# A change to a kernel

A Trainium2 kernel in raw Bass. Each change is traced through the code before it is run; then its result is given, and at the end why.

## The inputs

From the reference program:

~~~python
D_MODEL = 1024
BATCH = 1
SEQ = 256
DEPTH = 2
EPS = 1e-5
HEAD_DIM = 64
SSD_HEADS = 8
SSD_WIDTH = SSD_HEADS * HEAD_DIM
SSD_GROUPS = 2
SSD_STATE = 128
SSD_CHUNK = 128
CONV_K = 4
XBC_WIDTH = SSD_WIDTH + 2 * SSD_GROUPS * SSD_STATE
MOBA_HEADS = 4
MOBA_WIDTH = MOBA_HEADS * HEAD_DIM
MOBA_BLOCK = 256
MOBA_TOPK = 3
MOBA_QBLOCK = 64
SWA_HEADS = 4
SWA_KV_HEADS = 2
SWA_WIDTH = SWA_HEADS * HEAD_DIM
SWA_KV_WIDTH = SWA_KV_HEADS * HEAD_DIM
SWA_WINDOW = 128
SWA_BLOCK = 128
MIX_WIDTH = SSD_WIDTH + MOBA_WIDTH + SWA_WIDTH
N_IN = SSD_WIDTH + XBC_WIDTH + SSD_HEADS + 3 * MOBA_WIDTH + SWA_WIDTH + 2 * SWA_KV_WIDTH
PEER_HEADS = 8
PEER_TOPK = 16
PEER_NKEYS = 128
PEER_EXPERTS = PEER_NKEYS * PEER_NKEYS
PEER_DKEY = 256
PEER_HALF = PEER_DKEY // 2
PEER_CHUNK = 128
NSA_HEADS = 8
NSA_HEAD_DIM = 64
NSA_KV_HEADS = 2
NSA_GROUP = NSA_HEADS // NSA_KV_HEADS
NSA_WIDTH = NSA_HEADS * NSA_HEAD_DIM
KV_WIDTH = NSA_KV_HEADS * NSA_HEAD_DIM
CMP_LEN = 32
CMP_STRIDE = 16
def setup_inputs(seed=0):
    out = dict(first_inputs(seed))
    for name, value in second_inputs(seed + 1).items():
        if name != "x":
            out[name + "_2"] = value
    return out
def setup_inputs(seed=0):
    import zlib
    import numpy as np
    out = dict(_drawn_inputs(seed))
    spreads = {}
    factors = {'norm2_g': 2.884,
     'conv_b': 4.935,
     'ssd_norm_g': 3.953,
     'moba_norm_g': 4.514,
     'swa_sinks': 3.444,
     'swa_norm_g': 4.372,
     'ffn1_pre_g_2': 2.911,
     'ffn1_post_g_2': 3.714,
     'nsa_out_g_2': 3.427,
     'ret_gn_g_2': 6.096,
     'mix_post_g_2': 3.098,
     'xa_pre_g_2': 3.483,
     'xa_post_g_2': 3.343,
     'ffn2_pre_g_2': 5.3,
     'ffn2_post_g_2': 7.359}
    for name, (base, spread) in spreads.items():
        noise = np.random.default_rng([zlib.crc32(name.encode()), seed]).standard_normal(out[name].shape)
        drawn = base * np.exp(spread * noise) if base else spread * noise
        out[name] = __import__('jax').numpy.asarray(drawn.astype(out[name].dtype))
    for name, factor in factors.items():
        out[name] = (out[name] * factor).astype(out[name].dtype)
    return out
~~~

## The kernel

This version passes the check below. Parts that the changes do not touch are left out, as marked.

~~~python
from contextlib import ExitStack
import concourse.bass as bass
import numpy as np
from concourse import mybir
F32 = mybir.dt.float32
F32R = mybir.dt.float32r
BF16 = mybir.dt.bfloat16
U32 = mybir.dt.uint32
ALU = mybir.AluOpType
ACT = mybir.ActivationFunctionType
AX = mybir.AxisListType
P = 128
DEPTH = 2
D = 1024
T = 256
TT = T // P
KC = D // P
NBLK = 512
# ... lines 19 to 44 left out
NORMS_1 = (2 * DEPTH - 1) * TT
# ... lines 46 to 51 left out
R2 = dict(zip(["f1", "mix", "xa", "f2", "nsa", "ret", "end"], np.cumsum([0, D, D, D, D, 512, 512]).tolist()))
# ... lines 53 to 67 left out
    def fill(self, name, n, bank=None, times=1, parts=0, of=None, last=None, start=0):
# ... lines 69 to 86 left out
def plan_first(before=None):
# ... lines 88 to 198 left out
class At:
# ... lines 200 to 202 left out
        self.ps, self.ring = ps, ring
    def bank(self, name, i=0):
        return self.ps[:, self.plan.fills[name, i][0], :]
# ... lines 206 to 211 left out
    def filled(self, name, i=0, it=0):
        if (name, i) in self.plan.last_part:
            return self.part(self.plan, self.l, *self.plan.last_part[name, i]).done()
        b, _, n = self.plan.fills[name, i]
        return self.bf[b], self.l * self.plan.fill_count[b] + it + (self.plan.fill_base[b] + n + 1)
# ... lines 217 to 221 left out
    def empty_sem(self, name, i=0):
        return self.be[self.plan.fills[name, i][0]]
# ... lines 224 to 258 left out
        return self.sems["parts_done"], self._count(0)
# ... lines 260 to 262 left out
        return self.sems["parts_done"], self._count(SPLIT)
# ... lines 264 to 269 left out
def two_mixers_and_peer_then_nsa_retention_memory(nc, a, out, gates_dram, mem_dram, ada_dram):
# ... lines 271 to 274 left out
    with ctx:
        def sb(name, n, dt=F32):
            return ctx.enter_context(nc.sbuf_tensor(name, [P, n], dt))
        def sem(name):
            return ctx.enter_context(nc.semaphore(name))
# ... lines 280 to 286 left out
        mod = sb("mod", 6 * D)
# ... lines 288 to 292 left out
        hT = ctx.enter_context(nc.sbuf_tensor("hT", [P, KC, T], F32))
# ... lines 294 to 298 left out
        ps = ctx.enter_context(nc.psum_tensor("ps", [P, 8, NBLK], F32))
# ... lines 300 to 305 left out
        lower_ready, parts_done = sem("lower_ready"), sem("parts_done")
# ... lines 307 to 313 left out
        def S(name):
            if name not in signals:
                signals[name] = sem(name)
            return signals[name]
        def expert_part(l, it, n):
            return Part(it + (firsts[l].turn_base + firsts[l].turns - TURNS), n, piece_sems)
        def part(plan, l, name, i, after=0):
            return Part(l * plan.turns + plan.turn_base, plan.parts[name, i] + after, piece_sems)
# ... lines 322 to 351 left out
        tmpX = view(scr, 2048, 2048, "p (a n) -> p a n", a=TT)
# ... lines 353 to 435 left out
        SS, RR, RS = st[:, 0:8], st[:, 8:16], st[:, 16:24]
        EPS1_COL, EPS2_COL = st[:, 320:321], st[:, 321:322]
        def stat(i, n):
            return st[:, i:i + n]
# ... lines 440 to 445 left out
        def _(sp):
# ... lines 447 to 456 left out
            for (name, i), n in firsts[0].tiles.items():
                sp.sem_inc(S("held"), 1)
# ... lines 459 to 461 left out
            sp.sem_inc(S("held"), 1)
            for l in range(DEPTH):
# ... lines 464 to 493 left out
                def keep_row(tile):
                    sp.wait_ge(*k.emptied("row", 0, tile))
                    for b in range(2):
                        c = tile * NBLK + b * (NBLK // 2)
                        sp.dma_start(ada_dram[0:1, c:c + NBLK // 2], ada_row[b]).then_inc(ada_kept[b], 16)
# ... lines 499 to 525 left out
        def _(g):
            for b in range(8):
                g.sem_inc(banks_emptied[b], 1)
            for s in range(RING):
                g.sem_inc(tiles_used[s], 1)
            g.sem_inc(S("first_done"), 1)
            g.sem_inc(S("second_done"), 1)
            g.sem_inc(lower_ready, RAW)
            g.sem_inc(upper_used, SPLIT)
            g.sem_inc(parts_done, SPLIT)
            for b in range(2):
                g.sem_inc(gates_spilled[b], 16)
# ... lines 538 to 546 left out
        def _(pe):
# ... lines 548 to 552 left out
            def transposes(k, name, src, signal, value, busy=0, banks=range(4)):
                if busy:
                    keep_busy(k, name, busy)
                for t in range(TT):
                    pe.wait_ge(S(signal), value + (t + 1))
                    pe.sem_inc(S("held"), 1)
                    for i in banks:
                        if t == 0:
                            pe.wait_ge(*k.free(name, i))
                        for e in range(2):
                            c = 2 * i + e
                            m = nc.tensor.transpose(k.bank(name, i)[:, (2 * e + t) * P:(2 * e + t + 1) * P],
                                                    src[:, t, c * P:(c + 1) * P], ident)
                        if t == TT - 1:
                            m.then_inc(k.fill_sem(name, i), 1)
            def scaled_transposes(k, name, value, busy=0):
                if busy:
                    keep_busy(k, name, busy)
                for t in range(TT):
                    pe.wait_ge(S("diag"), value + (t + 1))
                    pe.sem_inc(S("held"), 1)
                    for i in range(4):
                        if t == 0:
                            pe.wait_ge(*k.free(name, i))
                        for e in range(2):
                            c = 2 * i + e
                            m = mm(k.bank(name, i)[:, (2 * e + t) * P:(2 * e + t + 1) * P],
                                   x[:, t, c * P:(c + 1) * P], diag[:, t, :], start=True, stop=True,
                                   skip_group_check=True)
                        if t == TT - 1:
                            m.then_inc(k.fill_sem(name, i), 1)
            def wait_for_half(fresh, half, c):
                k, name, signal, value, *turned = fresh
                if half == 0:
                    pe.wait_ge(S(signal), value + ((c // 2 + 2) % 4 if turned else c // 2) + 1)
# ... lines 588 to 667 left out
            def half_by_token(k, l, name, i, src=hT2, fresh=None):
                nb, later = i % 2, i // 2
# ... lines 670 to 672 left out
                for t in range(TT if not later else 0):
                    pe.wait_ge(*k.free(name, 2 * nb + t))
# ... lines 675 to 707 left out
            for l in range(DEPTH):
                k = at(firsts[l], 0)
                for i in range(0 if l else 12):
# ... lines 711 to 716 left out
                    if i == 0:
                        pe.wait_ge(S("mod_bias"), l * 16 + 16)
                        pe.sem_inc(S("held"), 1)
                    mm(k.bank("ada", i), ones[0:1, :], ada_bias[:, i * NBLK:(i + 1) * NBLK], start=False, stop=False)
                    pe.wait_ge(S("ada_acc"), l * 12 + (i + 1))
                    mm(k.bank("ada", i), ones, mod[:, i * NBLK:(i + 1) * NBLK], start=False, stop=True)\
                        .then_inc(k.fill_sem("ada", i), 1)
# ... lines 724 to 730 stand in the diff
                    b = k.bank("seg", i)
                    mm(b[:, 0:T], Aseg[:, i % 2, 0:P], tri_ones, start=True, stop=False, skip_group_check=True)
# ... lines 733 to 735 left out
                for i in range(4):
                    parts_by_feature(k, 0, "xbc", i, src=hT1, fresh=(k, "hT", "upper1", l * 12))
# ... lines 738 to 800 left out
                for i in range(SSD_H):
                    pe.wait_ge(S("m_ssd"), l * SSD_H + (i + 1))
                    c = slice(i * HD, (i + 1) * HD)
# ... lines 804 to 807 left out
                for i in range(4):
                    if i % 2 == 0:
# ... lines 810 to 816 stand in the diff
                    pe.wait_ge(*k.emptied("wq", i))
                for i in range(8):
# ... lines 819 to 884 left out
                    mm(k.bank("acc", i)[:, 0:2], zeros, cst[:, 0:2], start=False, stop=True,
                       skip_group_check=True).then_inc(k.fill_sem("acc", i), 1)
# ... lines 887 to 900 stand in the diff
                    for i in range(NSA_H):
                        q0 = HD * (i % 2)
# ... lines 903 to 965 left out
                pe.sem_inc(S("held"), 1)
# ... lines 967 to 1013 left out
                for i in range(4):
                    if i % 2 == 0:
                        signal, banks = ("ret_out", (2, 3)) if i == 0 else ("nsa_out", (0, 1))
# ... lines 1017 to 1054 left out
                parts_by_token(k, l, "xo", 0, 0, fresh=(k, "xO", "upper2", l * 8 + 4))
                parts_by_token(k, l, "xo", 2, 2)
                ffn("f2", 3)
        @block.scalar
        def _(act):
            f = nc.scalar.activation
            def root(tag, value):
                act.wait_ge(S(tag + "_inv_var"), value)
                f(RS, RR, ACT.Sqrt).then_inc(S(tag + "_rstd"), 1)
# ... lines 1064 to 1069 stand in the diff
            def take(k, name, i, dst, func=ACT.Copy, src=None, **kw):
                act.wait_ge(*k.filled(name, i))
                f(dst, k.bank(name, i) if src is None else src, func, **kw).then_inc(k.empty_sem(name, i), 1)
# ... lines 1073 to 1089 left out
            def upper_tokens(k, name, signal, banks=range(4), to=hT_up):
                for i in banks:
                    act.wait_ge(*k.filled(name, i))
                    f(to[:, 2 * i:2 * i + 2, :].rearrange("p c t -> p (c t)"), k.bank(name, i), ACT.Copy)\
                        .then_inc(S(signal), 1)
# ... lines 1095 to 1104 left out
            def mod_back(c0, c1):
                for b in range(2):
                    act.wait_ge(ada_kept[b], 16 * (c1 * D // NBLK))
# ... lines 1108 to 1113 left out
            for l in range(DEPTH):
# ... lines 1115 to 1131 left out
                def ahead(name, first_, n=1):
                    parts_ahead(firsts[l], 0, name, first_, n)
# ... lines 1134 to 1144 left out
                act.sem_inc(S("held"), 1)
# ... lines 1146 to 1183 left out
                root("one", 2 * l + 4)
                ahead("wout", 0)
                upper_tokens(k, "yT", "upper1", (0, 1))
# ... lines 1187 to 1193 stand in the diff
                    ahead("wq", i - 1, 2)
                    take(k, "wq", i, qT[:, 2 * i:2 * i + 2, :])
                for n in range(SPLIT):
# ... lines 1197 to 1199 left out
                def gelu(n, t, u):
# ... lines 1201 to 1203 left out
                    f(gact[t % AHEAD][:, u, :, :], k.bank("U", u), ACT.Gelu).then_inc(k.empty_sem("U", u), 1)
                def gates(i):
                    n = i // 2
                    act.wait_ge(gates_spilled[n % 2], l * (16 * GROUPS // 4) + (16 * (n // 2) + 16))
                    for j in range(2):
                        act.wait_ge(*k.filled("G", j, i))
                        f(gates_out[n % 2][:, :, 8 * (i % 2) + 4 * j:8 * (i % 2) + 4 * j + 4],
                          k.bank("G", j).rearrange("p (t i) -> p i t", t=4), ACT.Copy)\
                            .then_inc(k.empty_sem("G", j), 1)
                def ada_take(tile):
                    act.wait_ge(*k.filled("row", 0, tile))
                    act.sem_inc(S("held"), 1)
# ... lines 1216 to 1219 left out
                    m.then_inc(k.empty_sem("row"), 1)
                for n, (layer, t, u) in enumerate(expert_order()):
# ... lines 1222 to 1245 left out
                    if n == 2 * AHEAD:
                        act.wait_ge(S("chosen"), l + 1)
                        if l + 1 < DEPTH:
                            col1_in(1)
                        else:
# ... lines 1251 to 1260 stand in the diff
            act.wait_ge(S("fin_in"), 16)
            act.wait_ge(S("col_in"), 16)
            def rows(l, name, n, signal):
                act.dma_start(mod[:, R2[name]:R2[name] + n],
                              a["row2"][bass.ds(l, 1), R2[name]:R2[name] + n].broadcast_to([P, n]))\
                    .then_inc(S(signal), 16)
            for t in range(TT):
                act.wait_ge(S("x_peer"), (DEPTH - 1) * TT + (t + 1))
                square_sum(x[:, t, :], h[:, t, :], t)
                deviation(t, t, EPS1_COL)
            act.wait_ge(S("first_done"), DEPTH + 1)
            rows(0, "f1", 3 * D, "rows_in")
            rows(0, "nsa", D, "rows_in")
# ... lines 1274 to 1279 left out
            with act.Fori(0, DEPTH) as l:
                k = at(second, l)
                def upper_gains(name, g0):
                    for i in range(4):
                        act.wait_ge(*k.filled(name, i))
                        act.sem_inc(S("held"), 1)
# ... lines 1286 to 1289 left out
                def ahead(name, first_, n=1):
                    parts_ahead(second, l, name, first_, n)
                def before(n, t):
                    act.wait_ge(S("x_new"), (l * 4 + n) * TT + (t + 1))
                    square_sum(x[:, t, :], h[:, t, :], 4 + t)
                    deviation(2 + t, 4 + t, EPS2_COL)
                def after(n, name, i, factor):
                    if i == 2:
                        act.wait_ge(S("first_half"), (l * 4 + (n + 1)) * TT)
                        act.sem_inc(S("held"), 1)
                    act.wait_ge(*k.filled(name, i))
                    square_sum(k.bank(name, i), h[:, i % 2, (i // 2) * NBLK:(i // 2 + 1) * NBLK], i)
                    if i >= 2:
                        deviation(i - 2, i, SS[:, 4 + i:5 + i], scale=factor ** -2)
# ... lines 1304 to 1308 left out
                act.sem_inc(S("held"), 1)
                def ffn(name, n):
# ... lines 1311 to 1319 left out
                    for i in range(0, FC, 2):
                        j = i // 2
                        past = n // 3 * (FC // 2) + j
                        def first_halves(dst, part_):
                            for e in range(2):
                                act.wait_ge(*k.filled(name + "gu", 2 * part_ + e))
                                act.sem_inc(S("held"), 1)
# ... lines 1327 to 1332 left out
                        ahead(name + "gu", i + 1)
                        act.wait_ge(S("gate_sum"), l * FC + (past + 1))
# ... lines 1335 to 1344 stand in the diff
                upper_gains("nT", K2["mix"])
                for i in range(2):
# ... lines 1347 to 1354 left out
                for t in range(TT):
                    act.wait_ge(*k.filled("nsv", t))
                    act.sem_inc(S("held"), 1)
                    f(stat(152 + 24 * t, 24), k.bank("nsv", t)[:, 256:280], ACT.Sigmoid)
                for t in range(TT):
                    f(vt2[:, t, 0:256], k.bank("nsv", t)[:, 0:256], ACT.Copy).then_inc(k.empty_sem("nsv", t), 1)
# ... lines 1361 to 1372 left out
                act.wait_ge(*k.filled("hid"))
                f(hidc[0:30, :], k.bank("hid")[0:30, :], ACT.Silu).then_inc(k.empty_sem("hid"), 1)
# ... lines 1375 to 1378 left out
                f(stat(264, 8), stat(256, 8), ACT.Sqrt).then_inc(S("ret_rstd"), 1)
# ... lines 1380 to 1382 left out
                for t in range(TT):
                    take(k, "rg", t, gr[:, t, :], ACT.Silu)
# ... lines 1385 to 1394 stand in the diff
                    if i < TT:
                        before(2, i)
                for i in range(4):
                    if i % 2 == 0:
                        ahead("xv", i, 2)
                    take(k, "xv", i, vx[:, i % 2, (i // 2) * NBLK:(i // 2 + 1) * NBLK])
                    if i == 1:
                        upper_gains("xT", K2["xa"])
# ... lines 1403 to 1405 left out
                for i in range(XH):
# ... lines 1407 to 1410 left out
                              bias=st[:, 272 + j:273 + j], accum_out=st[:, 280 + j:281 + j])
                    m.then_inc(k.empty_sem("xS", i), 1)
# ... lines 1413 to 1422 stand in the diff
                rows(l + 1, "nsa", D, "rows_in")
                ffn("f2", 3)
        @block.vector
        def _(v):
            def mean_squares(parts, n):
                for j, (src, junk) in enumerate(parts):
                    v.tensor_tensor_reduce(out=junk, in0=src, in1=src, scale=1.0 / n[j], scalar=0.0, op0=ALU.mult,
                                           op1=ALU.add, accum_out=SS[:, j:j + 1])
            def rstd(tag, value, eps):
                v.drain()
                v.tensor_scalar(RR, SS, eps, None, ALU.add)
                v.drain()
                v.reciprocal(RR, RR).then_inc(S(tag + "_inv_var"), 1)
                v.wait_ge(S(tag + "_rstd"), value)
            def take(k, name, i, dst, src=None, scale=1.0):
                v.wait_ge(*k.filled(name, i))
                v.tensor_scalar(dst, k.bank(name, i) if src is None else src, scale, None, ALU.mult)\
                    .then_inc(k.empty_sem(name, i), 1)
            def masked_max(k, name, i, bias, dst, heads, top):
                v.wait_ge(*k.filled(name, i))
                v.sem_inc(S("held"), 1)
# ... lines 1444 to 1449 left out
                m.then_inc(k.empty_sem(name, i), 1)
# ... lines 1451 to 1460 left out
            def lower_tokens(k, name, lower_, signal, before, banks=range(4), upper_=hT_up):
                for n, i in enumerate(banks):
                    v.wait_ge(S(signal), before + (n + 1))
                    v.tensor_tensor(lower_[:, 2 * i:2 * i + 2, :].rearrange("p c t -> p (c t)"), k.bank(name, i),
                                    upper_[:, 2 * i:2 * i + 2, :].bitcast(F32).rearrange("p c t -> p (c t)"),
                                    ALU.subtract).then_inc(k.empty_sem(name, i), 1)
# ... lines 1467 to 1473 left out
            for l in range(DEPTH):
# ... lines 1475 to 1477 left out
                def normed(g0, value):
                    mean_squares([(x[:, t, :], h[:, t, :]) for t in range(TT)], [D] * TT)
                    rstd("one", value, EPS1)
                    for t in range(TT):
                        v.scalar_tensor_tensor(out=h[:, t, :], in0=x[:, t, :], scalar=RS[:, t:t + 1],
                                               in1=rowp[:, g0:g0 + D], op0=ALU.mult, op1=ALU.mult)
                    v.drain()
                def modulated(shift, signal):
# ... lines 1486 to 1489 left out
                    for t in range(TT):
                        v.tensor_tensor(h[:, t, :], h[:, t, :], mod[:, shift:shift + D], ALU.add)\
                            .then_inc(S(signal), 1)
                for i in range(0 if l else 12):
                    if i == RING:
                        v.wait_ge(S("par1_in"), 32)
                        v.wait_ge(S("x_in"), 16)
                        v.sem_inc(S("held"), 1)
                        normed(R1["n1"], 1)
                        v.wait_ge(S("mem_in"), 16)
                        mean_squares([(mem[:, t, :], mem_n[:, t, :]) for t in range(TT)], [D] * TT)
                        rstd("one", 2, EPS2)
                        for t in range(TT):
                            v.tensor_scalar(mem_n[:, t, :], mem[:, t, :], RS[:, t:t + 1], None, ALU.mult)\
# ... lines 1504 to 1506 left out
                    acc = mod[:, i * NBLK:(i + 1) * NBLK]
                    v.tensor_scalar(acc, w[:, 0, :], cT[:, 0:1], None, ALU.mult)
                    for c in range(1, ADA_DVE):
                        v.drain()
                        m = v.scalar_tensor_tensor(out=acc, in0=w[:, c, :], scalar=cT[:, c:c + 1], in1=acc,
                                                   op0=ALU.mult, op1=ALU.add)
# ... lines 1513 to 1525 stand in the diff
                    modulated(0, "h1")
                    for i in (0, 2):
# ... lines 1528 to 1530 left out
                else:
                    scaled_and_shifted(mod[:, D:2 * D], mod[:, 0:D], TT, "h1")
                    v.memset(xpad[:, :, 0:3], 0.0).then_inc(S("xpad0"), 1)
                def ahead(name, first_, n=1):
                    parts_ahead(firsts[l], 0, name, first_, n)
                lower_tokens(k, "hT", hT1[1], "upper1", l * 12)
# ... lines 1537 to 1541 left out
                for tap in range(4):
# ... lines 1543 to 1565 left out
                    elif tap == 2:
                        v.wait_ge(S("sp_exp"), l + 1)
                        v.tensor_scalar(y, u, 1.0, None, ALU.add).then_inc(S("sp_one"), 1)
# ... lines 1569 to 1589 left out
                def seg_in(i):
                    if i >= 2:
                        v.wait_ge(*k.filled("seg", i - 2))
# ... lines 1593 to 1613 left out
                for t in range(TT):
                    v.wait_ge(*k.filled("xs", t))
# ... lines 1616 to 1618 left out
                    v.tensor_tensor(xs[:, t, :].rearrange("p (h d) -> p h d", d=HD),
                                    k.bank("xs", t).rearrange("p (h d) -> p h d", d=HD),
                                    column(rowp[:, R1["dsk"]:R1["dsk"] + 8], HD), ALU.mult)\
                        .then_inc(k.empty_sem("xs", t), 1)
                for g_ in range(2):
                    v.wait_ge(*k.filled("cb", g_))
                    v.tensor_tensor(cbm[:, g_, :], k.bank("cb", g_)[:, 0:384], keep, ALU.mult)\
                        .then_inc(k.empty_sem("cb", g_), 1)
# ... lines 1627 to 1652 left out
                for name, c0, rc in (("mO", 512, 232), ("sO", 768, 240)):
                    v.wait_ge(*k.filled(name))
# ... lines 1655 to 1658 left out
                    m.then_inc(k.empty_sem(name), 1)
# ... lines 1660 to 1668 left out
                for t in range(TT):
                    v.wait_ge(*k.filled("y", t))
                    v.tensor_tensor(h[:, t, 0:SSD_W], k.bank("y", t), xs[:, t, :], ALU.add)\
                        .then_inc(k.empty_sem("y", t), 1)
# ... lines 1673 to 1680 left out
                for t in range(TT):
                    v.scalar_tensor_tensor(out=h[:, t, 0:SSD_W], in0=h[:, t, 0:SSD_W], scalar=RS[:, t:t + 1],
# ... lines 1683 to 1687 left out
                gain2 = mod[:, 4 * D:5 * D]
                v.scalar_tensor_tensor(out=gain2, in0=gain2, scalar=1.0, in1=rowp[:, R1["n2"]:R1["n2"] + D],
                                       op0=ALU.add, op1=ALU.mult)
                for nb in range(2):
                    c = slice(nb * NBLK, (nb + 1) * NBLK)
                    for t in range(TT):
# ... lines 1694 to 1701 stand in the diff
                    v.drain()
                scaled_and_shifted(gain2, mod[:, 3 * D:4 * D], 2 * l * TT, "h2")
                ahead("wout", 2)
                lower_tokens(k, "h2T", hT1[1], "upper1", l * 12 + 8)
# ... lines 1706 to 1713 left out
                v.sem_inc(S("held"), 1)
# ... lines 1715 to 1773 left out
                def hot(i):
                    if i >= 2:
                        v.wait_ge(*k.filled("G", 1, i - 2))
# ... lines 1777 to 1796 left out
                def ada_piece(s):
                    tile, i = divmod(s, KC)
                    acc = ada_acc[tile % 2]
                    if i == 0:
                        if tile >= 2:
                            v.wait_ge(*k.filled("row", 0, tile - 2))
                        v.wait_ge(S("ada_bias_in"), 16 * tile + 16)
                        v.sem_inc(S("held"), 1)
# ... lines 1805 to 1812 left out
                for n, (layer, t, u) in enumerate(expert_order()):
# ... lines 1814 to 1826 left out
                    if l + 1 < DEPTH:
# ... lines 1828 to 1832 left out
                        if n == 122:
                            v.wait_ge(S("mod_in"), 32)
                            v.wait_ge(S("par1_in"), 64)
                            v.sem_inc(S("held"), 1)
# ... lines 1837 to 1843 left out
                for t in range(TT):
                    for nb in range(2):
                        i = 2 * t + nb
                        v.wait_ge(*k.filled("acc", i))
                        v.tensor_tensor(tmpX[:, t, nb * NBLK:(nb + 1) * NBLK], k.bank("acc", i),
                                        mod[:, 5 * D + nb * NBLK:5 * D + (nb + 1) * NBLK], ALU.mult)\
                            .then_inc(k.empty_sem("acc", i), 1)
                    v.drain()
                    v.tensor_tensor(x[:, t, :], x[:, t, :], tmpX[:, t, :], ALU.add).then_inc(S("x_peer"), 1)
                v.drain().then_inc(S("first_done"), 1)
            v.wait_ge(S("fin_in"), 16)
            for t in range(TT):
                v.wait_ge(S("deviation"), NORMS_1 + (t + 1))
                v.reciprocal(RS[:, t:t + 1], RR[:, t:t + 1])
                v.drain()
                v.scalar_tensor_tensor(out=x[:, t, :], in0=x[:, t, :], scalar=RS[:, t:t + 1], in1=final_g,
                                       op0=ALU.mult, op1=ALU.mult).then_inc(S("x_new"), 1)
            with v.Fori(0, DEPTH) as l:
                k = at(second, l)
                def ahead(name, first_, n=1):
                    parts_ahead(second, l, name, first_, n)
                def lower_next(name, i):
# ... lines 1866 to 1908 stand in the diff
                def gains(name, g0, value):
                    for i in range(4):
                        v.wait_ge(S("upper_gain"), value + (i + 1))
                        v.sem_inc(S("held"), 1)
                        for c in (2 * i, 2 * i + 1):
                            m = v.scalar_tensor_tensor(out=hT2[1][:, c, :],
                                                       in0=k.bank(name, i)[:, (c % 2) * T:(c % 2 + 1) * T],
                                                       scalar=colp[:, g0 + c:g0 + c + 1],
                                                       in1=hT2[0][:, c, :].bitcast(F32), op0=ALU.mult,
                                                       op1=ALU.subtract)
                        m.then_inc(k.empty_sem(name, i), 1)
                def ffn(name, n):
# ... lines 1921 to 1928 left out
                    def halves_added(dst, i):
                        for e in range(2):
                            if e == 0:
                                v.wait_ge(S("first_halves"), l * (2 * FC) + (n // 3 * FC + i + 1))
                                v.sem_inc(S("held"), 1)
                            d_ = dst[:, e * T:(e + 1) * T]
                            v.tensor_tensor(d_, k.bank(name + "gu", 2 * i + e)[:, T:2 * T], d_, ALU.add)\
                                .then_inc(k.empty_sem(name + "gu", 2 * i + e), 1)
                    for i in range(0, FC, 2):
# ... lines 1938 to 1945 left out
                        v.sem_inc(S("held"), 1)
# ... lines 1947 to 1949 left out
                        v.tensor_tensor(hid2[1][:, i:i + 2, :].rearrange("p c t -> p (c t)"), gate_,
                                        hid2[0][:, i:i + 2, :].bitcast(F32).rearrange("p c t -> p (c t)"),
# ... lines 1952 to 1961 stand in the diff
                lower_next("f1gu", 0)
                v.wait_ge(S("col_in"), l * 16 + 16)
# ... lines 1964 to 1966 left out
                gains("nT", K2["mix"], l * 16 + 4)
                ahead("f1d", 11)
                ahead("nin", 0, 2)
                for s in range(2):
                    i = 2 + s
                    ahead("nin", i)
                    v.wait_ge(*k.filled("nin", i))
                    b = k.bank("nin", i).rearrange("p (g t) -> p g t", g=2)
                    v.tensor_copy(Z[0:HD, 2 * s:2 * s + 2, :], b[0:HD])
                    v.tensor_copy(Z[HD:P, 2 * s:2 * s + 2, 0:T - 1], b[HD:P, :, 1:T]).then_inc(k.empty_sem("nin", i), 1)
# ... lines 1977 to 1992 left out
                def maxima(name, dst, top, signal):
# ... lines 1994 to 1996 left out
                    v.tensor_scalar(stat(top + 16, 16), stat(top, 16), -1.0, None, ALU.mult).then_inc(S(signal), 1)
                sig = stat(152, 48).rearrange("p (a e) -> p a e", e=3)
                fac = stat(200, 48).rearrange("p (b a) -> p b a", b=3)
                def factor(br, total, signal):
                    v.wait_ge(S(signal), l + 1)
# ... lines 2002 to 2005 left out
                def combine(name, br):
                    for t in range(TT):
                        v.wait_ge(*k.filled(name, t))
                        src = k.bank(name, t).rearrange("p (h d) -> p h d", d=HD)
                        fa = column(fac[:, br, t * NSA_H:(t + 1) * NSA_H], HD)
                        if br == 2:
                            dst = onsa[:, t, :].rearrange("p (h d) -> p h d", d=HD)
                            v.tensor_tensor(dst, src, fa, ALU.mult).then_inc(k.empty_sem(name, t), 1)
                        else:
                            v.tensor_tensor(tmpB[:, t, :].rearrange("p (h d) -> p h d", d=HD), src, fa, ALU.mult)\
                                .then_inc(k.empty_sem(name, t), 1)
# ... lines 2017 to 2023 left out
                for i in range(RH):
                    v.wait_ge(*k.filled("rS", i))
                    v.tensor_tensor(rS[i], k.bank("rS", i)[:, 0:384], retm[:, i, :], ALU.mult)\
                        .then_inc(k.empty_sem("rS", i), 1)
# ... lines 2028 to 2034 left out
                for t in range(TT):
                    v.wait_ge(*k.filled("rO", t))
                    v.tensor_copy(ro[:, t, :], k.bank("rO", t)).then_inc(k.empty_sem("rO", t), 1)
# ... lines 2038 to 2059 left out
                v.reciprocal(stat(256, 8), stat(256, 8)).then_inc(S("ret_inv_var"), 1)
                combine("wO", 2)
                v.wait_ge(*k.filled("hidT"))
# ... lines 2063 to 2068 left out
                m.then_inc(k.empty_sem("hidT"), 1)
                v.wait_ge(*k.filled("kc"))
# ... lines 2071 to 2075 left out
                m.then_inc(k.empty_sem("kc"), 1)
# ... lines 2077 to 2079 left out
                v.wait_ge(*k.filled("cS"))
                v.tensor_tensor(cS, k.bank("cS")[:, 0:240], cb3, ALU.add).then_inc(k.empty_sem("cS"), 1)
# ... lines 2082 to 2096 left out
                def maxima(name, top, signal):
# ... lines 2098 to 2100 left out
                    v.tensor_scalar(stat(top + 16, 16), stat(top, 16), -1.0, None, ALU.mult).then_inc(S(signal), 1)
# ... lines 2102 to 2108 left out
                v.wait_ge(*k.filled("cPT"))
                v.tensor_copy(cPT[:, :], k.bank("cPT")).then_inc(k.empty_sem("cPT"), 1)
                ahead("rg", 0, 2)
                v.drain()
                for t in range(TT):
                    v.wait_ge(*k.emptied("rg", t))
                    v.tensor_tensor(h[:, t, 512:D], ro[:, t, :], gr[:, t, :], ALU.mult).then_inc(S("ret_out"), 1)
# ... lines 2116 to 2119 left out
                for t in range(TT):
                    v.scalar_tensor_tensor(out=h[:, t, 0:512], in0=onsa[:, t, :], scalar=RS[:, t:t + 1],
                                           in1=mod[:, R2["nsa"]:R2["nsa"] + 512], op0=ALU.mult, op1=ALU.mult)\
                        .then_inc(S("nsa_out"), 1)
                ahead("nout", 0)
                lower_tokens(k, "oT", hT2[1], "upper2", l * 8 + 2, (0, 1), hT2[0])
                ahead("nout", 1)
# ... lines 2127 to 2131 left out
                for c in range(KC):
                    m = v.scalar_tensor_tensor(out=memT2[1][:, c, :], in0=memnT[:, c, :],
                                               scalar=colp[:, K2["mem"] + c:K2["mem"] + c + 1],
# ... lines 2135 to 2141 stand in the diff
                gains("xT", K2["xa"], l * 16 + 8)
                ahead("xv", 2, 2)
                ahead("xq", 0, 4)
                for i in range(XH):
                    v.wait_ge(*k.filled("xS", i))
# ... lines 2147 to 2151 left out
                for i in range(XH):
                    v.wait_ge(*k.emptied("xS", i))
                    v.reciprocal(stat(288 + 2 * i, 2), stat(280 + 2 * i, 2))
                    v.drain()
                    for t in range(TT):
                        p_ = Px[:, i, t * T:(t + 1) * T]
                        m = v.tensor_scalar(p_, p_, stat(288 + 2 * i + t, 1), None, ALU.mult)
                    m.then_inc(S("xprob"), 1)
# ... lines 2160 to 2165 stand in the diff
                v.drain().then_inc(S("second_done"), 1)
def constants_first():
    i = np.arange(P)
# ... lines 2169 to 2202 left out
def weight_tiles(w, rows=D):
    kk, n = w.shape
    kg, nb = -(-kk // D), -(-n // NBLK)
# ... lines 2206 to 2210 left out
def t_tiles(w):
    kk, n = w.shape
    kg, nb = -(-kk // (4 * P)), -(-n // NBLK)
# ... lines 2214 to 2272 left out
~~~

## The check

Each version is built for the chip and then run in the instruction-level simulator with its race detector on. The run must end, and the outputs must be finite and agree with the reference within bounds. A version can fail by a data race, a semaphore race, a deadlock, NaN or inf, wrong values, a read of memory that it has not written, or a refusal by the build. The simulator fills memory that was never written with NaN and refuses most reads of bytes that still belong to an earlier tile.

## Change 1, to the kernel above

~~~diff
--- before.py
+++ after.py
@@ -724,7 +724,7 @@
                     pe.drain().then_inc(k.used_sem("ada", i), 1)
                 if l == 0:
                     transposes(k, "mT", mem_n, "memn", 0)
-                transposes(k, "hT", h, "h1", l * TT, busy=7 if l else 0)
+                transposes(k, "hT", h, "h1", l * TT, busy=5 if l else 0)
                 def seg(i):
                     pe.wait_ge(S("seg_in"), l * SSD_H + (i + 1))
                     pe.wait_ge(*k.free("seg", i))
@@ -810,7 +810,7 @@
                         signal, banks = ("att_out", (2, 3)) if i == 0 else ("ssd_out", (0, 1))
                         transposes(k, "yT", h, signal, l * TT, banks=banks)
                     half_by_token(k, 0, "wout", i, src=hT1, fresh=(k, "yT", "upper1", l * 12 + 4, True))
-                transposes(k, "h2T", h, "h2", l * TT, busy=4)
+                transposes(k, "h2T", h, "h2", l * TT, busy=2)
                 for i in range(8):
                     parts_by_feature(k, 0, "wq", i, src=hT1, fresh=(k, "h2T", "upper1", l * 12 + 8))
                 for i in range(8):
@@ -887,14 +887,14 @@
             with pe.Fori(0, DEPTH) as l:
                 k = at(second, l)
                 def ffn(f, n):
-                    scaled_transposes(k, f + "T", (l * 4 + n) * TT, busy=5 if n else 8)
+                    scaled_transposes(k, f + "T", (l * 4 + n) * TT, busy=2 if n else 4)
                     for i in range(FC):
                         doubled_by_feature(k, l, f + "gu", i, (k, f + "T", "upper_gain", (l * 4 + n) * 4))
                     for nb in range(2):
                         parts_by_token(k, l, f + "d", 6 * nb, 2 * nb, tiles=6, chunks=FC, src=hid2,
                                        made=l * FC + n // 3 * (FC // 2) if nb == 0 else None)
                 ffn("f1", 0)
-                scaled_transposes(k, "nT", (l * 4 + 1) * TT, busy=6)
+                scaled_transposes(k, "nT", (l * 4 + 1) * TT, busy=3)
                 for i in range(6):
                     parts_by_feature(k, l, "nin", i, fresh=(k, "nT", "upper_gain", (l * 4 + 1) * 4))
                 def all_scores(name, c0):
@@ -1064,6 +1064,8 @@
             def square_sum(src, junk, col):
                 f(junk, src, ACT.Square, scale=float(D) ** -0.5, accum_out=SS[:, col:col + 1])\
                     .then_inc(S("square"), 1)
+            def sqrt_table():
+                f(stat(322, 1), EPS1_COL, ACT.Sqrt)
             def deviation(n, src, bias, scale=1.0):
                 act.drain()
                 f(RR[:, n:n + 1], SS[:, src:src + 1], ACT.Sqrt, bias=bias, scale=scale).then_inc(S("deviation"), 1)
@@ -1187,7 +1189,7 @@
                 ahead("wout", 1, 3)
                 for t in range(TT):
                     act.wait_ge(S("x_mixed"), l * TT + (t + 1))
-                    square_sum(x[:, t, :], h[:, t, :], t)
+                    square_sum(x[:, t, :], tmpX[:, 0, :], t)
                     deviation(t, t, EPS1_COL)
                 upper_tokens(k, "h2T", "upper1")
                 for i in range(1, 8, 2):
@@ -1251,10 +1253,11 @@
                             act.dma_start(final_g, a["final_g"].rearrange("(o n) -> o n", o=1).broadcast_to([P, D]))\
                                 .then_inc(S("fin_in"), 16)
                             act.dma_start(colp[:, 0:K2["end"]], a["col2"][0]).then_inc(S("col_in"), 16)
+                sqrt_table()
                 if l + 1 < DEPTH:
                     for t in range(TT):
                         act.wait_ge(S("x_peer"), l * TT + (t + 1))
-                        square_sum(x[:, t, :], h[:, t, :], t)
+                        square_sum(x[:, t, :], tmpX[:, t, :], t)
                         deviation(t, t, EPS1_COL)
                     act.wait_ge(S("first_done"), l + 2)
                     mod_back(5, 6)
@@ -1335,10 +1338,14 @@
                         act.sem_inc(S("held"), 1)
                         f(sgate[:, j % 2, :], sgate[:, j % 2, :], ACT.Silu).then_inc(S("gate_silu"), 1)
                         first_halves(sup[:, j % 2, :], i + 1)
-                    for i in range(4):
-                        if i % 2 == 0:
-                            ahead(name + "d", 3 * i, 6)
+                    sqrt_table()
+                    ahead(name + "d", 0, 6)
+                    for i in range(2):
                         after(n, name + "d", i, 0.5)
+                    ahead(name + "d", 6, 5)
+                    for i in range(2, 4):
+                        after(n, name + "d", i, 0.5)
+                    ahead(name + "d", 11)
                 ffn("f1", 0)
                 for t in range(TT):
                     before(1, t)
@@ -1385,10 +1392,13 @@
                 upper_tokens(k, "oT", "upper2", (2, 3), to=hT2[0])
                 root("two", l + 1)
                 upper_tokens(k, "oT", "upper2", (0, 1), to=hT2[0])
-                for i in range(4):
-                    if i % 2 == 0:
-                        ahead("nout", i, 2)
+                ahead("nout", 0, 2)
+                for i in range(2):
                     after(1, "nout", i, 1.0)
+                ahead("nout", 2)
+                for i in range(2, 4):
+                    after(1, "nout", i, 1.0)
+                ahead("nout", 3)
                 for i in range(4):
                     ahead("xk", i)
                     take(k, "xk", i, kx[:, 2 * i:2 * i + 2, :])
@@ -1413,10 +1423,14 @@
                 for i in range(XH):
                     take(k, "xPT", i, PTx[:, i, :])
                 upper_tokens(k, "xO", "upper2", to=hT2[0])
-                for i in range(4):
-                    if i % 2 == 0:
-                        ahead("xo", i, 2)
+                sqrt_table()
+                ahead("xo", 0, 2)
+                for i in range(2):
                     after(2, "xo", i, 1.0)
+                ahead("xo", 2)
+                for i in range(2, 4):
+                    after(2, "xo", i, 1.0)
+                ahead("xo", 3)
                 for t in range(TT):
                     before(3, t)
                 rows(l + 1, "f1", 3 * D, "rows_in")
@@ -1513,13 +1527,13 @@
                     m.then_inc(S("ada_acc"), 1)
                 def scaled_and_shifted(gain, shift, value, signal):
                     for t in range(TT):
+                        v.tensor_tensor(h[:, t, :], x[:, t, :], gain, ALU.mult)
+                    for t in range(TT):
                         v.wait_ge(S("deviation"), value + (t + 1))
                         v.reciprocal(RS[:, t:t + 1], RR[:, t:t + 1])
                         v.drain()
-                        v.scalar_tensor_tensor(out=h[:, t, :], in0=x[:, t, :], scalar=RS[:, t:t + 1], in1=gain,
-                                               op0=ALU.mult, op1=ALU.mult)
-                        v.drain()
-                        v.tensor_tensor(h[:, t, :], h[:, t, :], shift, ALU.add).then_inc(S(signal), 1)
+                        v.scalar_tensor_tensor(out=h[:, t, :], in0=h[:, t, :], scalar=RS[:, t:t + 1], in1=shift,
+                                               op0=ALU.mult, op1=ALU.add).then_inc(S(signal), 1)
                 if l == 0:
                     for i in range(12):
                         v.wait_ge(*k.emptied("ada", i))
@@ -1694,8 +1708,7 @@
                         v.wait_ge(*k.filled("wout", 2 * nb + t))
                         v.tensor_tensor(tmpA[:, t, :], k.bank("wout", 2 * nb + t), mod[:, 2 * D:3 * D][:, c], ALU.mult)\
                             .then_inc(k.empty_sem("wout", 2 * nb + t), 1)
-                    v.drain()
-                    for t in range(TT):
+                        v.drain()
                         m = v.tensor_tensor(x[:, t, c], x[:, t, c], tmpA[:, t, :], ALU.add)
                         if nb == 1:
                             m.then_inc(S("x_mixed"), 1)
@@ -1866,43 +1879,36 @@
                     lower_part(part(second, l, name, i))
                 def reciprocal_of(n, value):
                     v.wait_ge(S("deviation"), l * 16 + (NORMS_1 + TT + value))
-                    v.reciprocal(RS[:, n:n + 1], RR[:, n:n + 1])
+                    return v.reciprocal(RS[:, n:n + 1], RR[:, n:n + 1])
                 def scaling(n, t):
                     reciprocal_of(2 + t, 4 * n + t + 1)
                     v.drain()
                     v.tensor_scalar(diag[:, t, :], ident, RS[:, 2 + t:3 + t], None, ALU.mult).then_inc(S("diag"), 1)
+                def gained(name, g0, nb):
+                    c = slice(nb * NBLK, (nb + 1) * NBLK)
+                    for t in range(TT):
+                        v.wait_ge(*k.filled(name, 2 * nb + t))
+                        v.sem_inc(S("held"), 1)
+                        m = v.tensor_tensor(tmpX[:, t, c], k.bank(name, 2 * nb + t), mod[:, g0:g0 + D][:, c], ALU.mult)
+                        if nb == 0:
+                            m.then_inc(k.empty_sem(name, t), 1)
                 def first_half(n, factor):
                     for t in range(TT):
                         v.wait_ge(S("square"), l * 24 + (NORMS_1 + TT + 6 * n + 3 + t))
                         m = v.tensor_scalar(SS[:, 6 + t:7 + t], SS[:, t:t + 1], EPS2, factor ** -2, ALU.add, ALU.mult)\
                             .then_inc(S("first_half"), 1)
                 def post_norm(n, name, g0, next_part=None):
-                    def normed(t):
-                        for nb in range(2):
-                            c = slice(nb * NBLK, (nb + 1) * NBLK)
-                            v.scalar_tensor_tensor(out=tmpX[:, t, c], in0=k.bank(name, 2 * nb + t),
-                                                   scalar=RS[:, t:t + 1], in1=mod[:, g0:g0 + D][:, c], op0=ALU.mult,
-                                                   op1=ALU.mult).then_inc(k.empty_sem(name, 2 * nb + t), 1)
-                    def added(t):
-                        v.tensor_tensor(x[:, t, :], x[:, t, :], tmpX[:, t, :], ALU.add).then_inc(S("x_new"), 1)
-                    for i in range(4):
-                        v.wait_ge(*k.filled(name, i))
-                        v.sem_inc(S("held"), 1)
-                    reciprocal_of(0, 4 * n + 3)
-                    v.drain()
-                    normed(0)
-                    reciprocal_of(1, 4 * n + 4)
-                    v.drain()
-                    added(0)
-                    normed(1)
+                    gained(name, g0, 1)
+                    for t in range(TT):
+                        reciprocal_of(t, 4 * n + 3 + t).then_inc(k.empty_sem(name, 2 + t), 1)
+                        v.drain()
+                        v.scalar_tensor_tensor(out=x[:, t, :], in0=tmpX[:, t, :], scalar=RS[:, t:t + 1], in1=x[:, t, :],
+                                               op0=ALU.mult, op1=ALU.add).then_inc(S("x_new"), 1)
                     if next_part:
                         ahead(next_part, 0)
-                    elif n < 3:
+                    if n < 3:
                         scaling(n + 1, 0)
-                    v.drain()
-                    added(1)
                     if next_part:
-                        scaling(n + 1, 0)
                         ahead(next_part, 1)
                     if n < 3:
                         scaling(n + 1, 1)
@@ -1952,10 +1958,12 @@
                                         ALU.subtract).then_inc(S("hidden"), 1)
                     ahead(name + "d", 0, 8)
                     first_half(n, 0.5)
-                    ahead(name + "d", 8, 2)
+                    ahead(name + "d", 8)
                     if name == "f2":
                         v.wait_ge(S("row_f2_in"), l * 16 + 16)
                         v.sem_inc(S("held"), 1)
+                    gained(name + "d", R2[name], 0)
+                    ahead(name + "d", 9)
                     post_norm(n, name + "d", R2[name])
                 for t in range(TT):
                     scaling(0, t)
@@ -2135,7 +2143,8 @@
                                                in1=memT2[0][:, c, :].bitcast(F32), op0=ALU.mult, op1=ALU.subtract)
                 m.then_inc(S("memT"), 1)
                 first_half(1, 1.0)
-                ahead("nout", 2, 2)
+                ahead("nout", 2)
+                gained("nout", R2["mix"], 0)
                 post_norm(1, "nout", R2["mix"], next_part="xk")
                 ahead("xk", 2, 2)
                 ahead("xv", 0, 2)
@@ -2160,6 +2169,7 @@
                 lower_tokens(k, "xO", hT2[1], "upper2", l * 8 + 4, upper_=hT2[0])
                 ahead("xo", 0, 2)
                 first_half(2, 1.0)
+                gained("xo", R2["xa"], 0)
                 post_norm(2, "xo", R2["xa"])
                 ahead("xo", 2)
                 ffn("f2", 3)
~~~

### Trace

1. Hunks, in order.
- PE: `busy=` counts shrink for hT, h2T, f1T, f2T and nT.
- ACT: new `sqrt_table()` writes `stat(322, 1)` from `EPS1_COL`.
- ACT: the squares of x after `x_mixed` and, where `l + 1 < DEPTH`, after `x_peer` put their junk in tmpX instead of h.
- ACT: `ahead` calls are regrouped around `after` for d, nout and xo.
- DVE: `scaled_and_shifted` multiplies by gain before the deviation wait.
- DVE: the wout drain moves inside the t loop.
- DVE: new `gained`, a rewritten `post_norm`, and `reciprocal_of` returns its instruction.
- DVE: ffn, nout and xo call `gained(..., 0)`, and the `ahead` counts in ffn and nout change.

2. PE busy. `keep_busy(k, name, busy)` is left out. It is called only before the t loop, with smaller nonzero counts, and no printed wait value contains `busy`. Nothing printed depends on the count.

3. `sqrt_table`. Is column 322 free and inside `st`? The width of `st` is left out. Printed columns reach 321 (`EPS2_COL`). No printed line reads 322. `EPS1_COL` was already read by `deviation` on the same engine before the first call. There is no evidence of a fault.

4. `scaled_and_shifted`. `h = x * gain` now runs before the deviation wait, so would ACT's junk write to h collide with it? Both square loops that precede it now write tmpX, so h belongs to DVE there. At h2 the earlier reader of h is PE's yT transposes. DVE has waited for `k.filled("wout", ...)`, which PE fills after them. The in-place second operation follows a `v.drain()`. The algebra is (x·gain)·RS + shift, as before. The `v.drain()` after the wout loop orders gain2 and x. Closed.

5. Junk in tmpX. In the x_peer loop, ACT writes `tmpX[:, t, :]` after `x_peer` for t, which the add that read that tmpX increments; DVE then works on the other t. Closed. In the mixed loop, ACT writes `tmpX[:, 0, :]` while DVE may write `tmpA[:, 1, :]`. Where tmpA lies in scr is left out, so this stays open.

6. wout loop. Per t it does multiply, drain, add into x, with a drain after both t. tmpA for nb=1 is rewritten after that drain. Closed.

7. `gained(..., 0)` increments the empty semaphore after DVE's own read. Could PE refill while ACT still squares bank 0 or 1? `first_half` precedes it at all three sites and waits `square` >= l*24 + NORMS_1 + TT + 6n + 3 + t. With two `before` squares and four `after` squares per n, 6n+3 and 6n+4 are exactly the squares of i=0 and i=1. NORMS_1 + TT = 6 + 2 = 8 first-part squares: four at x_mixed, two at x_peer, two at the end. The order holds for refill and for concurrent reading.

8. `gained(..., 1)`. DVE waits only for `filled(2 + t)` and reads that bank, while ACT's `after` for i=2,3 also waits only for filled and first_half. The old code read bank 2 + t only after the matching deviation. The Trainium skill's PSUM page says ScalarE and VectorE reads of one bank and quadrant together collide, reads against reads included. Refill is protected, because `reciprocal_of(t, ...)` waits for the deviation before it increments empty. The two overlapping reads have no order between them. Whether the detector counts a read against a read is not shown, so this is a possible B.

9. Empty counts: fills 0 and 1 get one increment from `gained`, 2 and 3 one from the reciprocal. Two DVE reads released by a later DVE instruction rest on the strict FIFO of that queue. tmpX is read after a drain. x_new still rises once per t. `diag` rises for t=0 then t=1. Counts agree.

10. Weight parts. What does DVE's `ahead` cover? In the old ffn: d 0..7, then 8 and 9, then `post_norm` waited for all four fills, which need tiles 0..11; `ahead("f1d", 11)` comes only after that. So a DVE `ahead` at i serves a part about two later: 9 serves d 11, and the last two of a family serve the next family's first two. Likewise xo 0 and 1 came before the wait on all xo fills, with four tiles.

11. ACT regrouping under that reading: d 0..10 and xo or nout 0..2 come before `after(2)`, and only the last call is deferred, whose part belongs to the next family. Each family's own last part is still served before the waiting fill. The full sequence stays: d 0..11, nout 0..3, xo 0..3. No part is lost on ACT.

12. DVE, the same census. ffn: old 0..7, 8, 9; new 0..7, 8, `gained`, 9. Complete; `gained` nb=0 needs only tiles 0..5, lowered already. xo: 0, 1, `gained`, post_norm, 2; unchanged in content. nout: old `ahead("nout", 0)`, `ahead("nout", 1)`, `ahead("nout", 2, 2)` = 0, 1, 2, 3. New: 0, 1, then `ahead("nout", 2)`, `gained`, `post_norm`. Does `post_norm` supply 3? Its calls are `ahead(next_part, 0)` and `ahead(next_part, 1)`, xk 0 and xk 1, as before, followed by `ahead("xk", 2, 2)`. No added line has nout 3 on DVE; the added `ahead("nout", 3)` is in the ACT block.

13. Consequence. By step 10, nout 3 lowers a part in the next family, xk 1. The `lower_ready` and piece counters are cumulative, with expected values from the plan (`k`, `l`, `Part(...)`), not from the calls made. One lowering, with its increment, is missing in every trip of the loop. If PE waits for exactly that part, it stops at xk 1. If the increment of a later part satisfies the count, PE runs one part behind with a stale lower half. Then at xo DVE lowers the last xo part and waits in `gained("xo", R2["xa"], 1)` for `filled`. PE needs one more increment for that part, which DVE gives only in `ahead("xo", 2)` after `post_norm`. DVE waits on PE and PE on DVE. Both branches end in a stall within the first trip, l = 0. The bodies of `parts_ahead` and the PE wait are left out, but both readings agree.

14. Weighing. The missing `ahead("nout", 3)` on DVE stops the run on every schedule. The shared bank reads of step 8 come earlier in time but depend on overlap and on the detector's rule for reads. scr aliasing and `st` width are unseen. The forecast is that the run will not end: PE and DVE will wait on each other after the nout stage in the first trip of the second loop.

Verdict before the run: it deadlocks (chance of passing: 5 in 100).

### Result

The version failed with a data race.

~~~text
PsumBankConflict: PSUM bank conflict (core 0): DVE READ(ps) and the earlier Activation READ(ps) both use PSUM bank 2, partitions 0-31, and nothing orders them: the earlier instruction is Activation instruction #887 and engine DVE is only synchronized with Activation instructions through #885.
Prior Instruction I-23960 : ACT Activation wait:S[parts_done]>=R[Activation_tmp_23943] out=[dt.float32@h_set+512:[[2048, 128], [1, 512]], dt.float32@stats_set+2:[[384, 128], [1, 1]]] in=[dt.float32@ps_set+1024:[[4096, 128], [1, 512]], 0, 0.03125, 0] func=ActivationFunctionType.Square  update:S[square]++1
Current Instruction I-30146 : DVE TensorTensor out=[dt.float32@scr_set+2560:[[6144, 128], [1, 512]]] in=[dt.float32@ps_set+1024:[[4096, 128], [1, 512]], dt.float32@mod_set+512:[[6144, 128], [1, 512]]] op=AluOpType.mult 
~~~

## Trying a fix

Step 8 found this: DVE's `gained(name, g0, 1)` reads `ps_set+1024`, bank 2 of `f1d`, beside Activation #887, the square into `stats_set+2`. DVE needs the fourth square, count 6n+6. Step 12's missing DVE `ahead("nout", 3)` is a second fault, likely hidden behind it; both are mended.

~~~diff
--- before.py
+++ after.py
@@ -1899,4 +1899,5 @@
                             .then_inc(S("first_half"), 1)
                 def post_norm(n, name, g0, next_part=None):
+                    v.wait_ge(S("square"), l * 24 + (NORMS_1 + TT + 6 * n + 6))
                     gained(name, g0, 1)
                     for t in range(TT):
@@ -2146,4 +2147,5 @@
                 ahead("nout", 2)
                 gained("nout", R2["mix"], 0)
+                ahead("nout", 3)
                 post_norm(1, "nout", R2["mix"], next_part="xk")
                 ahead("xk", 2, 2)
~~~

The wait puts both DVE reads after the squares of banks 2 and 3 at all four norms. Those squares wait for PE's fills and `first_half`, and stand behind ACT's own `ahead` calls; DVE gives `first_half` and its earlier `ahead` calls before this wait, so no cycle appears; the next square needs `x_new`. The restored part comes before xk 0 and likely waits for ACT's late `ahead("nout", 3)`, which does not need DVE's later work. The remaining risk is the earlier write of tmpX, whose neighbours in scr are left out. Chance of passing: 77 in 100.

The patched version passed the check.

The run confirms that the two edits together pass, but the patched version was not run on a chip. The wait cures the fault with more order than needed. "DVE needs the fourth square" is true of bank 3 only: bank 2 needs 6n+5. Its multiply gives up overlap with ACT's last square. A wait per t in `gained` would keep it. `ahead("nout", 3)` guessed at left-out bodies and was not tested alone.

## Why change 1 failed

The deciding rule is that two engines may not use one PSUM bank and quadrant with nothing between them to order them, reads included. The message shows the checker applying it, and the Trainium skill's PSUM page states it for the chip. Before the change, `normed(t)` read the bank after `reciprocal_of`, whose deviation ACT issues after the same square. A chip would be harmed on overlap: it raises `PSUM_COLLISION` and colliding reads mostly get wrong data.

The trace in hindsight. Step 8 found the pair, then left the matter at "Whether the detector counts a read against a read is not shown". The page it cites counts reads against reads, and the result reports the conflict as a failure.

Step 14 ranked the missing DVE `ahead("nout", 3)` first, although the `nout` stage follows `ffn("f1", 0)`, where the conflict is met. Its "depend on overlap" holds for the harm on a chip but was wrong for the check: the checker objects to missing order, not to timing.

The stall argued in steps 12 and 13 was never run. The patched version restores the call together with the wait, so its pass does not show whether the missing call alone would stop the run. The count in step 7, 8 + 6n+3 and 6n+4, is right, and the patched version's wait extends it to the fourth square.

To carry over. When a PSUM read is moved earlier, check that it is still ordered, before or after, against every other engine's access to the same bank and quadrant, reads included. Waiting for the fill that releases both readers puts no order between them.
